# A change to a kernel

A Trainium2 kernel in Tile. Each change is traced through the code before it is run; then its result is given, and at the end why.

## The inputs

From the reference program:

~~~python
D_MODEL = 1024
BATCH = 1
SEQ = 512
DEPTH = 2
N_MIXERS = 2
N_HGRN_LAYERS = (DEPTH + 1) // 2
N_DSA_LAYERS = DEPTH // 2
HGRN_EXPAND = 128
HGRN_HEADS = D_MODEL // HGRN_EXPAND
HGRN_DK = HGRN_EXPAND
HGRN_DV = D_MODEL // HGRN_HEADS
HGRN_CHUNK = 32
ATT_HEADS = 16
ATT_HEAD_DIM = D_MODEL // ATT_HEADS
ATT_KV_HEADS = 2
ATT_GROUP = ATT_HEADS // ATT_KV_HEADS
IDX_HEADS = 8
IDX_HEAD_DIM = 64
TOPK_MAX = 256
Q_BLOCK = 128
DSA_SPLITS = (ATT_HEADS * ATT_HEAD_DIM, ATT_KV_HEADS * ATT_HEAD_DIM, ATT_KV_HEADS * ATT_HEAD_DIM,
              IDX_HEADS * IDX_HEAD_DIM, IDX_HEAD_DIM, IDX_HEADS)
DSA_IN_WIDTH = sum(DSA_SPLITS)
REL_BUCKETS = 32
REL_MAX_DIST = 128
D_FF = 2816
CONV_WIDTH = 3
EPS = 1e-6
NEG_BIG = -1e30
TINY = 1e-30
kernel_name = "hybrid_hgrn2_dsa_convffn_trunk"
_drawn_inputs = setup_inputs
def setup_inputs(seed: int = 0) -> dict:
    key = jax.random.key(seed)
    ks = jax.random.split(key, 16)
    D = D_MODEL
    def dense(k, shape, fan_in):
        return jax.random.normal(k, shape, jnp.float32) * fan_in ** -0.5
    return {
        "x": jax.random.normal(ks[0], (BATCH, SEQ, D), jnp.float32),
        "attn_norm": 1.0 + 0.05 * jax.random.normal(ks[1], (DEPTH, D), jnp.float32),
        "ffn_norm": 1.0 + 0.05 * jax.random.normal(ks[2], (DEPTH, D), jnp.float32),
        "hgrn_w_in": dense(ks[3], (N_HGRN_LAYERS, D, 4 * D), D),
        "hgrn_w_out": dense(ks[4], (N_HGRN_LAYERS, D, D), D),
        "hgrn_gate_norm": 1.0 + 0.05 * jax.random.normal(ks[5], (N_HGRN_LAYERS, HGRN_DV), jnp.float32),
        "hgrn_lower_bounds": 0.1 * jax.random.normal(ks[6], (N_HGRN_LAYERS, D), jnp.float32),
        "dsa_w_in": dense(ks[7], (N_DSA_LAYERS, D, DSA_IN_WIDTH), D),
        "dsa_w_out": dense(ks[8], (N_DSA_LAYERS, D, D), D),
        "rel_bias": 0.1 * jax.random.normal(ks[9], (REL_BUCKETS, ATT_HEADS), jnp.float32),
        "ffn_w_up": dense(ks[10], (DEPTH, D, 2 * D_FF), D),
        "ffn_conv_w": dense(ks[11], (DEPTH, CONV_WIDTH, 2 * D_FF), CONV_WIDTH),
        "ffn_conv_b": 0.01 * jax.random.normal(ks[12], (DEPTH, 2 * D_FF), jnp.float32),
        "ffn_w_down": dense(ks[13], (DEPTH, D_FF, D), D_FF),
        "final_norm": 1.0 + 0.05 * jax.random.normal(ks[14], (D,), jnp.float32),
    }
def setup_inputs(seed=0):
    import zlib
    import numpy as np
    out = dict(_drawn_inputs(seed))
    spreads = {}
    factors = {'rel_bias': 5.201, 'ffn_conv_b': 4.448}
    for name, (base, spread) in spreads.items():
        noise = np.random.default_rng([zlib.crc32(name.encode()), seed]).standard_normal(out[name].shape)
        drawn = base * np.exp(spread * noise) if base else spread * noise
        out[name] = __import__('jax').numpy.asarray(drawn.astype(out[name].dtype))
    for name, factor in factors.items():
        out[name] = (out[name] * factor).astype(out[name].dtype)
    return out
~~~

## The kernel

This version passes the check below. Parts that the changes do not touch are left out, as marked.

~~~python
from contextlib import ExitStack
import concourse.bass as bass
import concourse.tile as tile
from concourse import mybir
from concourse._compat import with_exitstack
from concourse.masks import make_identity
F32 = mybir.dt.float32
F32R = mybir.dt.float32r
BF16 = mybir.dt.bfloat16
U8 = mybir.dt.uint8
AF = mybir.ActivationFunctionType
ALU = mybir.AluOpType
PSUM = bass.MemoryType.PSUM
DRAM = bass.MemoryType.DRAM
P = 128
D = 1024
T = 512
KB = D // P
TT = T // P
EPS = 1e-6
NEG = -1e30
TINY = 1e-30
DFF = 2816
FB = DFF // P
NH = 8
AH = 16
BAND = 384
LEVELS = (4, 8, 16)
REL_BUCKETS = 32
REL_MAX = 128
START, RATE, LEV = 3.8, 0.55, 1.25
@with_exitstack
def trunk(ctx: ExitStack, tc: tile.TileContext, xT, vecs, convs, hgrn_w_in, hgrn_w_out, dsa_w_in, dsa_w_out,
          rel_bias, ffn_w_up, ffn_w_down, c_masks, c_onehot, out, dbg=None, stop=99):
    nc = tc.nc
    dbg = dbg or {}
    ctx.enter_context(tc.manual_schedule(engines={mybir.EngineType.PE}))
    const = ctx.enter_context(tc.tile_pool(name="const", bufs=1))
    wraw = ctx.enter_context(tc.tile_pool(name="wraw", bufs=3))
    wsp = ctx.enter_context(tc.tile_pool(name="wsp", bufs=3))
    ps = ctx.enter_context(tc.tile_pool(name="ps", bufs=8, space=PSUM))
    dram = ctx.enter_context(tc.tile_pool(name="dram", bufs=1, space=DRAM))
    def bank(name):
        return ps.tile([P, 512], F32, name=name, tag="bank")
    def show(key, ap):
        if key in dbg:
            nc.sync.dma_start(dbg[key], ap)
    xp = ctx.enter_context(tc.tile_pool(name="xp", bufs=1))
    hT = xp.tile([P, KB, T], F32, name="hT")
    xh = xp.tile([P, KB, T], F32R, name="xh")
    xl = xp.tile([P, KB, T], F32R, name="xl")
    nrm = ctx.enter_context(tc.tile_pool(name="nrm", bufs=2))
    cols = const.tile([P, 49], F32, name="cols")
    nc.scalar.dma_start(cols, vecs)
    gn_col = cols[:, 48:49]
    ident = const.tile([P, P], F32, name="ident")
    make_identity(nc, ident)
    convc = const.tile([P, 2, 4, 2 * FB], F32, name="convc")
    ones = const.tile([P, 2], F32, name="ones")
    nc.vector.memset(ones, 1.0)
    warm = const.tile([P, 2], F32, name="warm")
    nc.scalar.activation(warm, ones, AF.Exp)
    half = const.tile([P, 4], F32, name="half")
    nc.gpsimd.memset(half, -0.5)
    ones_r = const.tile([P, P], F32R, name="ones_r")
    nc.vector.memset(ones_r.bitcast(F32), 1.0)
    wb = bank("wb")
    for _ in range(8):
        nc.tensor.matmul(wb, ones_r, ones_r[:, None, :].to_broadcast([P, 4, P]), start=True, stop=True)
    rstd_c = const.tile([P, TT], F32, name="rstd_c")
    rstd_r = const.tile([P, T], F32, name="rstd_r")
    far = const.tile([P, AH], F32, name="far")
    sqa = const.tile([P, T], F32, name="sqa")
    Z = dram.tile([AH, P, BAND], F32, name="Z")
    def gain(base, k):
        return cols[:, base + k:base + k + 1]
    def late_constants():
        yield 6.0
        raw = wraw.tile([P, 1024], F32, name="wr", tag="wr")
# ... lines 80 to 82 left out
        for i in range(3):
            nc.vector.tensor_copy(pairs[:, i], mk[:, None, i * 64:i * 64 + 64].to_broadcast([P, TT, 64]))
        nc.scalar.dma_start(convc.rearrange("p l w b -> p (l w b)"), convs)
        nc.scalar.dma_start(far, bass.AP(tensor=rel_bias.tensor, offset=rel_bias.offset + (REL_BUCKETS - 1) * AH,
                                         ap=[[0, P], [1, AH]]))
        rb, oneh = raw[:REL_BUCKETS, 1000:1000 + AH], raw[:REL_BUCKETS, 576:576 + BAND]
        nc.scalar.dma_start(rb, rel_bias)
        nc.scalar.dma_start(oneh, c_onehot)
        yield 6.0
        pz = bank("pz")
        nc.tensor.matmul(pz[:AH, :BAND], rb, oneh, start=True, stop=True)
        bz = mk[:AH, :BAND]
        nc.vector.tensor_copy(bz[:, :256], pz[:AH, :256])
        nc.vector.memset(bz[:, 256:], NEG)
        nc.scalar.dma_start(Z, bz[:, None, :].to_broadcast([AH, P, BAND]))
    def split_gain(base, k):
        nc.scalar.activation(xh[:, k, :], hT[:, k, :], AF.Copy, scale=gain(base, k))
        nc.vector.scalar_tensor_tensor(xl[:, k, :], hT[:, k, :], gain(base, k), xh[:, k, :].bitcast(F32),
                                       op0=ALU.mult, op1=ALU.subtract)
    lo_engine = [nc.vector]
    def split(dst_h, dst_l, src, lo=nc.vector, hi=None):
        if hi:
            hi.tensor_copy(dst_h, src)
        else:
            nc.scalar.activation(dst_h, src, AF.Copy)
        lo.tensor_tensor(dst_l, src, dst_h.bitcast(F32), op=ALU.subtract)
    def wunit(src, nk, n, first=False, dst=None):
        raw = wraw.tile([P, 1024], F32, name="wr", tag="wr")
        rv = raw[:, :nk * n].rearrange("p (k n) -> p k n", k=nk)
        nc.sync.dma_start(rv, src.rearrange("(k p) n -> p k n", p=P))
        if dst:
            hi, lo = (a.rearrange("p a b -> p (a b)") for a in dst)
        else:
            hi = wsp.tile([P, 1024], F32R, name="whi", tag="whi")
            lo = wsp.tile([P, 1024], F32R, name="wlo", tag="wlo")
        split(hi[:, :nk * n], lo[:, :nk * n], raw[:, :nk * n], lo_engine[0], nc.vector if first else None)
        return (hi[:, :nk * n].rearrange("p (k n) -> p k n", k=nk),
                lo[:, :nk * n].rearrange("p (k n) -> p k n", k=nk))
    def mm3(o, ah, al, bh, bl, start, stop):
        nc.tensor.matmul(o, ah, bh, start=start, stop=False)
        nc.tensor.matmul(o, ah, bl, start=False, stop=False)
        nc.tensor.matmul(o, al, bh, start=False, stop=stop)
    def proj_T(w, c0, n=P, hook=None):
        wh, wl = wunit(w[:, c0:c0 + n], KB, n)
        o = bank("pj")
        for k in range(KB):
            mm3(o[:n], wh[:, k, :], wl[:, k, :], xh[:, k, :], xl[:, k, :], k == 0, k == KB - 1)
            yield 0.65
            if hook and k in hook:
                hook[k]()
        return o
    side, done = [], set()
    def add_side(gen, rate=1.0):
        side.append([gen, rate, 0.0])
    def step(e):
        c = next(e[0], None)
        if c is None:
            side.remove(e)
        else:
            e[2] -= c
    def weave(gen):
        for c in gen:
            for e in list(side):
                e[2] += c * e[1]
                while e in side and e[2] > 0:
                    step(e)
    def drain(until=lambda: False):
        while side and not until():
            step(side[0])
            side.append(side.pop(0)) if side else None
    def square(n, pool=None):
        if n == 0:
            nc.scalar.activation(sqa, hT[:, n, :], AF.Square)
        else:
            sq = pool.tile([P, T], F32, name="sq", tag="tmp", bufs=3) if pool else nrm.tile([P, T], F32, name="sq", bufs=1)
            nc.scalar.activation(sq, hT[:, n, :], AF.Square)
            (nc.gpsimd if pool else nc.vector).tensor_tensor(sqa, sqa, sq, op=ALU.add)
    def after_block(base, n):
        if base is not None:
            split_gain(base, n)
        square(n)
        if base is None:
            add_side(turn_out(n))
    def turn_out(n):
        nc.scalar.activation(hT[:, n, :], hT[:, n, :], AF.Copy, scale=gain(40, n))
        yield 4.0 + 1.2 * (n % 4)
        pt = bank("pt")
        for t in range(TT):
            nc.tensor.transpose(pt[:, t * P:(t + 1) * P], hT[:, n, t * P:(t + 1) * P], ident)
        nc.scalar.activation(hT[:, n, :], pt, AF.Copy)
        yield 0.5
    def norm_chain(wait=3.6):
# ... lines 175 to 178 left out
        dg = nrm.tile([P, T], F32, name="sq", bufs=1).rearrange("p (a b) -> p a b", b=P)
        ms = nrm.tile([P, TT], F32, name="ms")
# ... lines 181 to 192 left out
    def rows():
        assert f"rows{len(norms)}" in done
        return rstd_r
    def out_proj(w, nk, bh, bl, base, need=None, pre=(), groups=((0, 4), (4, 2), (6, 1), (7, 1))):
        pre = list(pre)
        for n0, nn in groups:
            acc = [bank("px") for _ in range(nn)]
            step_k = 8 // nn
            for k0 in range(0, nk, step_k):
                kn = min(step_k, nk - k0)
                wh, wl = pre.pop(0) if pre else wunit(w[k0 * P:(k0 + kn) * P, n0 * P:(n0 + nn) * P], kn, nn * P)
                for kk in range(kn):
                    k = k0 + kk
                    if need:
                        need(k)
                    for n in range(nn):
                        mm3(acc[n], wh[:, kk, n * P:(n + 1) * P], wl[:, kk, n * P:(n + 1) * P],
                            bh[:, k, :], bl[:, k, :], k == 0, k == nk - 1)
                        yield 0.65
            for n in range(nn):
                nc.vector.tensor_tensor(hT[:, n0 + n, :], acc[n], hT[:, n0 + n, :], op=ALU.add)
                after_block(base, n0 + n)
    def last_blocks(w, nk, bh, bl):
        parts = []
        for hf in range(2):
# ... lines 218 to 234 left out
    def leave(hf, n, acc, cs):
        h, s2 = hT[:, 6 + n, cs], nrm.tile([P, T], F32, name="sq", bufs=1)[:, :256]
# ... lines 237 to 244 left out
        pt, pq = leaving[hf], leaving["pq", hf]
# ... lines 246 to 254 left out
        ms = nrm.tile([P, TT], F32, name="ms")
# ... lines 256 to 265 left out
    def ffn(l, next_base):
        with tc.tile_pool(name=f"ff{l}", bufs=1) as fp, tc.tile_pool(name=f"fw{l}", bufs=2) as fw:
            ah = fp.tile([P, FB, T], F32R, name="ah")
            al = fp.tile([P, FB, T], F32R, name="al")
            ub = [fp.tile([P, T + 2], F32, name=f"ub{i}") for i in range(4)]
            for u in ub:
                nc.gpsimd.memset(u[:, 0:2], 0.0)
            def conv(o, b, i):
                u = ub[i]
                nc.vector.tensor_tensor(u[:, 2:], o, rows(), op=ALU.mult)
                c = fw.tile([P, T], F32, name="c", bufs=4)
                cc = [convc[:, l, w, b:b + 1] for w in range(4)]
                nc.scalar.activation(c, u[:, 2:], AF.Identity, scale=cc[2], bias=cc[3])
                nc.vector.scalar_tensor_tensor(c, u[:, 1:T + 1], cc[1], c, op0=ALU.mult, op1=ALU.add)
                nc.vector.scalar_tensor_tensor(c, u[:, 0:T], cc[0], c, op0=ALU.mult, op1=ALU.add)
                return c
            def finish(j, pg, pu):
                g = conv(pg, j, (2 * j) % 4)
                nc.scalar.activation(g, g, AF.Silu)
                u = conv(pu, FB + j, (2 * j + 1) % 4)
                nc.vector.tensor_tensor(g, g, u, op=ALU.mult)
                split(ah[:, j, :], al[:, j, :], g)
            def up():
                pend = None
                for j in range(FB):
                    pg = yield from proj_T(ffn_w_up[l], j * P)
                    if pend:
                        finish(*pend)
                    pu = yield from proj_T(ffn_w_up[l], DFF + j * P)
                    pend = (j, pg, pu)
                yield 0
                finish(*pend)
# ... lines 298 to 307 left out
    hg = sh.enter_context(tc.tile_pool(name="hg", bufs=1))
    hw = sh.enter_context(tc.tile_pool(name="hw", bufs=2))
    masks = hg.tile([P, len(LEVELS), P], U8, name="masks")
    pairs = hg.tile([P, 3, TT, 64], U8, name="pairs")
    vN = hg.tile([P, TT, D], F32, name="vN")
    oh = hg.tile([P, NH, T], F32R, name="oh")
    ol = hg.tile([P, NH, T], F32R, name="ol")
    lb_e = hg.tile([P, NH], F32, name="lb_e")
    lb = hg.tile([P, NH], F32, name="lb")
    omlb = hg.tile([P, NH], F32, name="omlb")
    lbr = hg.tile([P, NH], F32, name="lbr")
    bl = cols[:, 32:40]
    def lower_bound():
        nc.vector.tensor_tensor(lb_e, bl, bl, op=ALU.subtract)
        nc.scalar.activation(lb_e, lb_e, AF.Exp)
        nc.vector.reciprocal(lbr, lb_e)
        nc.vector.tensor_tensor(lb_e, lb_e, lbr, op=ALU.mult)
        nc.vector.tensor_tensor(lb, lb_e, lb_e, op=ALU.subtract)
        nc.vector.tensor_scalar(omlb, lb, -1.0, 1.0, op0=ALU.mult, op1=ALU.add)
# ... lines 327 to 362 left out
    def values_out():
        for t in range(TT):
            nc.scalar.activation(vN[:, t, :512], vacc[t], AF.Copy, scale=rstd_c[:, t:t + 1])
    heads = {}
    def fq(h):
        hs = slice(h, h + 1)
        pf = yield from proj_T(w_in, D + h * P)
        f = hw.tile([P, T], F32, name="f", bufs=3)
        k = hw.tile([P, T], F32, name="k", bufs=3)
        def forget():
            fr = hw.tile([P, T], F32, name="fr", tag="tmp", bufs=3)
            nc.vector.tensor_tensor(fr, pf, rows(), op=ALU.mult)
            nc.scalar.activation(f, fr, AF.Sigmoid)
            nc.scalar.activation(k, fr, AF.Sigmoid, scale=-1.0)
            nc.vector.tensor_scalar(f, f, omlb[:, hs], lb[:, hs], op0=ALU.mult, op1=ALU.add)
            nc.vector.tensor_scalar(f, f, TINY, None, op0=ALU.max)
            nc.vector.tensor_scalar(k, k, omlb[:, hs], None, op0=ALU.mult)
            if h == 0:
                values_out()
        pq = yield from proj_T(w_in, h * P, hook={3: forget})
        q = hw.tile([P, T], F32, name="q", bufs=3)
        nc.vector.tensor_tensor(q, pq, rows(), op=ALU.mult)
        heads[h] = [q, f, k]
    def gate(h):
        pg = yield from proj_T(w_in, 3 * D + h * P)
        g = hw.tile([P, T], F32, name="g")
        nc.vector.tensor_tensor(g, pg, rows(), op=ALU.mult)
        gs = hw.tile([P, T], F32, name="gs", tag="tmp", bufs=3)
        nc.scalar.activation(gs, g, AF.Sigmoid)
        nc.gpsimd.tensor_tensor(g, g, gs, op=ALU.mult)
        heads[h].append(g)
    def recur(h):
        q, f, k = heads[h]
        Sd = hw.tile([P, TT, P], F32, name="Sd")
        S1 = hw.tile([P, 2, P], F32, name="S1")
        S2 = hw.tile([P, 2, 256], F32, name="S2")
        qf = hw.tile([P, T], F32, name="qf")
        nc.vector.tensor_tensor(qf, q, f, op=ALU.mult)
        w = [hw.tile([P, T], F32, name=f"w{i}", tag="tmp", bufs=3) for i in range(3)]
        q2, k2, f2 = (a.rearrange("p (n two) -> p n two", two=2) for a in (qf, k, f))
        q4, k4 = (a.rearrange("p (n four) -> p n four", four=4) for a in (qf, k))
        ftree = hw.tile([P, T], F32, name="ftree")
# ... lines 405 to 429 left out
        wp = []
        for i, n in enumerate((512, 512, 256)):
            wh = hw.tile([P, n], F32R, name=f"wh{i}", bufs=1)
            wl = hw.tile([P, n], F32R, name=f"wl{i}", bufs=1)
# ... lines 434 to 452 left out
        while m < T:
# ... lines 454 to 474 left out
            if m in (16, 32):
                kc = hw.tile([P, 256], F32, name="kc")
# ... lines 477 to 505 left out
        sq = hw.tile([P, P], F32, name="sqo")
        so = hw.tile([P, TT], F32, name="so")
# ... lines 508 to 510 left out
        ro = hw.tile([P, TT], F32, name="ro")
        nc.gpsimd.tensor_tensor(ro, so, half, op=ALU.pow)
        y = hw.tile([P, TT, P], F32, name="y")
# ... lines 514 to 518 left out
        pt = bank("pt")
# ... lines 520 to 523 left out
        nc.vector.scalar_tensor_tensor(g, pt, gn_col, g, op0=ALU.mult, op1=ALU.mult)
# ... lines 525 to 539 left out
    def need(k):
        drain(lambda: k in done)
    weave(out_proj(hgrn_w_out[0], KB, oh, ol, 16, need))
    assert not side
    show("oh", oh.bitcast(F32))
    sh.close()
    show("h1", hT)
    if stop <= 1:
        return
    ffn(0, 8)
    show("h2", hT)
    if stop <= 2:
        return
    w_in = dsa_w_in[0]
    O_K, O_V, O_QI = D, D + P, D + 2 * P
    O_KI = O_QI + 512
    with ExitStack() as sx:
        ds_ = sx.enter_context(tc.tile_pool(name="ds", bufs=1))
        bias = ds_.tile([P, AH, T], F32, name="bias")
        qh = ds_.tile([P, KB, T], F32R, name="qh")
        ql = ds_.tile([P, KB, T], F32R, name="ql")
        kh = [ds_.tile([P, T], F32R, name=f"kh{i}") for i in range(2)]
        kl = [ds_.tile([P, T], F32R, name=f"kl{i}") for i in range(2)]
        rows2 = (slice(0, 64), slice(64, 128))
        def stack(b, src, lo):
            a, c = qh[:, b, :], ql[:, b, :]
            top_, bot = rows2
            nc.scalar.activation(a[top_], src[top_], AF.Copy)
            nc.scalar.activation(c[bot], src[bot], AF.Copy)
            lo.tensor_tensor(a[bot], src[top_], a[top_].bitcast(F32), op=ALU.subtract)
            lo.tensor_tensor(c[top_], src[bot], c[bot].bitcast(F32), op=ALU.subtract)
        vh = ds_.tile([P, 3, 2, 192], F32R, name="vh")
        vl = ds_.tile([P, 3, 2, 192], F32R, name="vl")
        vf = ds_.tile([P, 3, 2, 192], F32, name="vf")
        sel = [None] + [ds_.tile([P, (t + 1) * P], BF16, name=f"sel{t}") for t in range(1, TT)]
        identb = ds_.tile([P, P], BF16, name="identb")
        wN = ds_.tile([P, TT, 8], F32, name="wN")
        scs = ds_.tile([P, 9 * P], F32, name="scs")
        sc = [None, scs[:, 7 * P:], scs[:, 4 * P:7 * P], scs[:, :4 * P]]
        m8 = ds_.tile([P, TT, 8], F32, name="m8")
        with ExitStack() as sy:
            iy = sx.enter_context(tc.tile_pool(name="iy", bufs=1))
            ix = sy.enter_context(tc.tile_pool(name="ix", bufs=1))
            ki_h = ix.tile([P, T], F32R, name="ki_h")
            ki_l = ix.tile([P, T], F32R, name="ki_l")
            def scaled(o, n=P, c=1.0):
                tmp = iy.tile([P, T], F32, name="tmp")
                if n < P:
                    nc.vector.tensor_tensor(tmp[:n], o[:n], rows()[:n], op=ALU.mult)
                    return tmp
                nc.scalar.activation(tmp[:n], o[:n], AF.Copy, scale=c)
                nc.gpsimd.tensor_tensor(tmp[:n], tmp[:n], rows()[:n], op=ALU.mult)
                return tmp
            kw = []
            def kw_evac(o):
                tmp = scaled(o, 72)
                for r in (slice(0, 64), slice(64, 128)):
                    nc.scalar.activation(ki_h[r], tmp[:64], AF.Copy)
                nc.vector.tensor_tensor(ki_l[:64], tmp[:64], ki_h[:64].bitcast(F32), op=ALU.subtract)
                nc.vector.tensor_tensor(ki_l[64:], tmp[:64], ki_h[:64].bitcast(F32), op=ALU.subtract)
                kw.append(tmp)
            def kw_weights():
                tmp = kw.pop()
                pw = bank("pw")
                for t in range(TT):
                    nc.tensor.transpose(pw[:, t * 72:(t + 1) * 72], tmp[:72, t * P:(t + 1) * P], ident[:72, :72])
                for t in range(TT):
                    nc.vector.tensor_scalar(wN[:, t, :], pw[:, t * 72 + 64:(t + 1) * 72], 8 ** -0.5 * 64 ** -0.5,
                                            rstd_c[:, t:t + 1], op0=ALU.mult, op1=ALU.mult)
            def setup():
                yield 7.0
                nc.sync.dma_start(bias[:, :, 256:],
                                  bass.AP(tensor=Z.tensor, offset=Z.offset + 127,
                                          ap=[[BAND - 1, P], [P * BAND, AH], [1, 256]]))
                nc.vector.tensor_copy(identb, ident)
                for a in (vh.bitcast(F32), vl.bitcast(F32), vf):
                    nc.gpsimd.memset(a, 0.0)
                for h in range(0, AH, 4):
                    nc.scalar.activation(bias[:, h:h + 4, :256], far[:, h:h + 4, None].to_broadcast([P, 4, 256]), AF.Copy)
                    yield 3.0
            def head_in():
                pk = yield from proj_T(w_in, O_KI, 72)
                for b in range(4):
                    o = yield from proj_T(w_in, O_QI + b * P,
                                          hook=({7: lambda: kw_evac(pk)}, {2: kw_weights}, None, None)[b])
                    lo_engine[0] = nc.gpsimd
                    stack(4 + b, o, nc.vector)
            def dots():
                for t in range(1, TT):
                    w = (t + 1) * P
                    ts_ = slice(t * P, (t + 1) * P)
                    for b in range(4):
                        o = [bank("pi") for _ in range(2)]
                        for r in (slice(0, P), None):
                            for e in range(2):
                                r_ = r or rows2[e]
                                nc.tensor.matmul(o[e][:, :w], (qh, ql)[e][r_, 4 + b, ts_], (ki_h if r else ki_l)[r_, :w],
                                                 start=bool(r), stop=not r)
                        yield 0.22 * (t + 1)
                        for e in range(2):
                            i = 2 * b + e
                            if i == 0:
                                nc.vector.tensor_scalar(sc[t], o[e][:, :w], 0.0, wN[:, t, 0:1],
                                                        op0=ALU.max, op1=ALU.mult)
                            else:
                                r_ = ix.tile([P, T], F32, name="relu", bufs=2)
                                nc.scalar.activation(r_[:, :w], o[e][:, :w], AF.Relu)
                                nc.vector.scalar_tensor_tensor(sc[t], r_[:, :w], wN[:, t, i:i + 1], sc[t],
                                                               op0=ALU.mult, op1=ALU.add)
                    nc.gpsimd.affine_select(sc[t][:, w - P:], sc[t][:, w - P:], pattern=[[-1, P]], base=0,
                                            channel_multiplier=1, compare_op=ALU.is_ge, fill=NEG)
                    done.add(f"sc{t}")
                    if t == 1:
                        add_side(top((1,)), 0.4)
            def top(ts):
                while any(f"sc{t}" not in done for t in ts):
                    yield 0.5
                for r in range(16):
                    for t in ts:
                        nc.vector.max(m8[:, t, :], sc[t])
                    for t in ts:
                        nc.vector.match_replace(sc[t], m8[:, t, :], sc[t], -3e38)
                    yield sum(2 * (0.065 + (t + 1) * P / 960) for t in ts)
                for t in ts:
                    nc.vector.tensor_scalar(sel[t], sc[t], -2e38, NEG, op0=ALU.is_gt, op1=ALU.mult)
                    done.add(f"sel{t}")
                if 3 not in ts:
                    add_side(top((2, 3)), 0.55)
            def k_out(pk):
                tmp = scaled(pk)
                for g in range(2):
                    r, r_ = rows2[g], rows2[1 - g]
                    split(kh[g][r], kl[g][r], tmp[r], nc.gpsimd)
                    nc.scalar.activation(kh[g][r_], kh[g][r].bitcast(F32), AF.Copy)
                    nc.scalar.activation(kl[g][r_], kl[g][r].bitcast(F32), AF.Copy)
            def v_out():
                tmp = kw.pop()
                pt = bank("pt")
                for s in range(TT):
                    nc.tensor.transpose(pt[:, s * P:(s + 1) * P], tmp[:, s * P:(s + 1) * P], ident)
                ptv = pt.rearrange("p (s g c) -> p s g c", s=TT, g=2)
                split(vh[:, :, :, 64:128], vl[:, :, :, 64:128], ptv[:, :3])
                nc.scalar.activation(vf[:, :2, :, 64:128], ptv[:, :2], AF.Copy)
                nc.scalar.activation(vf[:, 2, :, 64:128], ptv[:, 3], AF.Copy)
            def rest_in():
                pk = yield from proj_T(w_in, O_K)
                pv = yield from proj_T(w_in, O_V, hook={3: lambda: k_out(pk)})
                for b in range(KB):
                    lo_engine[0] = nc.vector if b >= 6 else nc.gpsimd
                    o = yield from proj_T(w_in, b * P, hook={3: lambda: kw.append(scaled(pv)), 7: v_out}
                                          if b == 0 else None)
                    tmp = scaled(o, P, 0.125)
                    stack(b, tmp, nc.gpsimd)
                    done.add(f"q{b}")
                done.add("q8")
            add_side(norm_chain())
            add_side(setup())
# ... lines 697 to 699 left out
            for c in rest:
                weave([c])
                if "q1" in done and "sc3" in done:
                    break
        at = sx.enter_context(tc.tile_pool(name="at", bufs=2))
        pth = xh.rearrange("p k t -> p (k t)")
        ptl = xl.rearrange("p k t -> p (k t)")
        p3s = at.tile([P, 1280], F32, name="p3s", bufs=1)
        probs = {}
        def masked(b, e):
            return scs[:, e * T:e * T + T]
        def mask3(b):
            if b < KB and f"m{b}" not in done:
                done.add(f"m{b}")
                for e in range(2):
                    nc.gpsimd.tensor_tensor(masked(b, e), bias[:, 2 * b + e, :], sel[3], op=ALU.add)
        def scores(u):
            hf, b = u
            g = b // 4
            tiles = (2 * hf, 2 * hf + 1)
            if hf == 0:
                pb = [bank("pl") for _ in range(2)]
                ps_ = {(t, e): pb[e][:, t * 256:t * 256 + 256] for t in tiles for e in range(2)}
            else:
                ps_ = {}
            mx = [at.tile([P, 2], F32, name="mx", bufs=6) for e in range(2)]
            L = [[None, None], [None, None]]
            def products(t):
                w = (t + 1) * P
                wp = max(w, 256)
                ts_ = slice(t * P, t * P + P)
                if hf:
                    for e in range(2):
                        ps_[t, e] = bank("pl")
                if t == 3:
                    mask3(b)
                elif t:
                    for e in range(2):
                        nc.tensor.matmul(ps_[t, e][:, :w], identb, sel[t], start=True, stop=False)
                for k_, r in ((kh, None), (kl, rows2)):
                    for e in range(2):
                        r_ = r[e] if r else slice(0, P)
                        nc.tensor.matmul(ps_[t, e][:, :wp], (qh, ql)[e][r_, b, ts_], k_[g][r_, :wp],
                                         start=t in (0, 3) and k_ is kh, stop=k_ is kl)
            def biased(j, t):
                w = (t + 1) * P
                for e in range(2):
                    L[e][j] = at.tile([P, 384 + j * P], F32, name=f"L{j}", bufs=4)
                    nc.vector.tensor_tensor_reduce(L[e][j][:, :w], ps_[t, e][:, :w],
                                                   masked(b, e) if t == 3 else bias[:, 2 * b + e, (3 - t) * P:],
                                                   scale=1.0,
                                                   scalar=-3e38, op0=ALU.add, op1=ALU.max,
                                                   accum_out=mx[e][:, j:j + 1])
            for j, t in enumerate(tiles):
                products(t)
                if hf:
                    biased(j, t)
                yield 1.2 * max(t, 1) / 3
            if hf == 0:
                for j, t in enumerate(tiles):
                    biased(j, t)
            for e in range(2):
                nm = at.tile([P, 2], F32, name="nm", bufs=4)
                sm = at.tile([P, 2], F32, name="sm", bufs=4)
                rs = at.tile([P, 2], F32, name="rs", bufs=4)
                nc.vector.tensor_scalar(nm, mx[e], -1.0, None, op0=ALU.mult)
                for j, t in enumerate(tiles):
                    l = L[e][j][:, :(t + 1) * P]
                    nc.scalar.activation(l, l, AF.Exp, bias=nm[:, j:j + 1], accum_out=sm[:, j:j + 1])
                nc.vector.reciprocal(rs, sm)
                for j, t in enumerate(tiles):
                    l = L[e][j][:, :(t + 1) * P]
                    if t == 3:
                        nc.gpsimd.tensor_tensor(l, l, rs[:, j:j + 1].to_broadcast([P, T]), op=ALU.mult)
                    else:
                        nc.vector.tensor_scalar(l, l, rs[:, j:j + 1], None, op0=ALU.mult)
            probs[u] = L
            if {"sel3", "q8"} <= done:
                later = [c for f, c in units[units.index(u) + 1:] if f]
                mask3(later[0] if later else KB)
        def mixv(u):
            hf, b = u
            kv = b // 4
            L = probs.pop(u)
            ns = 2 * hf + 1
            pf = []
            slots = []
            for e in range(2):
                slot = slots_used[0] % 4 * 768
                slots_used[0] += 1
                slots.append(slot)
                if hf:
                    p3 = p3s[:, 768 + slot // 6:768 + slot // 6 + P]
                else:
                    p3 = p3s[:, e * 384:e * 384 + 384]
                for s0 in range(0, ns + 1, 2):
                    pt = bank("pt")
                    for s in (s0, s0 + 1):
                        for j in range(2):
                            if s < ns or j == 1:
                                c = (s - s0) * 256 + (j * P if s < ns else 0)
                                nc.tensor.transpose(pt[:, c:c + P], L[e][j][:, s * P:(s + 1) * P], ident)
                    n = 256 * min(2, ns - s0)
                    c = slice(slot + s0 * 256, slot + s0 * 256 + n)
                    if hf == 0:
                        nc.scalar.activation(p3, pt[:, :384], AF.Copy)
                    else:
                        split(pth[:, c], ptl[:, c], pt[:, :n])
                        if s0 + 1 == ns:
                            nc.scalar.activation(p3, pt[:, 256:384], AF.Copy)
                    yield 0.4
                pf.append(p3)
            yield None
            o = bank("pav")
            for e in range(2):
                c = slice(64, 192) if e == 0 else slice(0, 128)
                if hf == 0:
                    nc.tensor.matmul(o[:, :256], vf[:, 0, kv, c], pf[e][:, :256], start=e == 0, stop=False)
                    yield 0.43
                else:
                    for s in range(ns):
                        sl = slice(slots[e] + s * 256, slots[e] + s * 256 + 256)
                        mm3(o[:, :256], vh[:, s, kv, c], vl[:, s, kv, c], pth[:, sl], ptl[:, sl],
                            e == 0 and s == 0, False)
                        yield 0.33
                nc.tensor.matmul(o[:, P:256], vf[:, 1 + hf, kv, c], pf[e][:, -P:], start=False, stop=e == 1)
                yield 0.22
            c = slice(hf * 256, hf * 256 + 256)
            split(qh[:, b, c], ql[:, b, c], o[:, :256])
        slots_used = [0]
        units = [(0, b) for b in range(6)]
        for b in range(KB):
            units += [(1, b)] + ([(0, 6 + b)] if b < 2 else [])
        DEPTH = 2
        def attend():
            late = ()
            for i in range(-DEPTH, len(units) + 1):
                if i == 0:
                    yield 5.0
                m = mixv(units[i]) if 0 <= i < len(units) else iter(())
                for c in m:
                    if c is None:
                        break
                    yield c
                if i == len(units) - 1:
                    prefetch()
                if i + DEPTH < len(units):
                    hf, b = units[i + DEPTH]
                    while ("sel3" if hf else "sel1") not in done or f"q{KB if hf else min(b + 2, KB)}" not in done:
                        yield 0.3
                    yield from scores((hf, b))
                yield from late
                late = ()
                if i >= 0 and i < len(units):
                    if units[i][0]:
                        late = m
# ... lines 856 to 858 left out
        def prefetch():
            pre.append(wunit(dsa_w_out[0][:2 * P, :4 * P], 2, 4 * P))
            pre.append(wunit(dsa_w_out[0][2 * P:4 * P, :4 * P], 2, 4 * P))
        att = attend()
        add_side(att, 1.5)
        weave(rest)
        lo_engine[0] = nc.vector
        side[:] = [e for e in side if e[0] is not att]
        weave(att)
        assert not side
        show("oT", qh.bitcast(F32))
        weave(out_proj(dsa_w_out[0], KB, qh, ql, 24, pre=pre))
    show("h3", hT)
    if stop <= 3:
        return
    ffn(1, None)
    drain()
def laid_out(i):
    import numpy as np
    rows = [i["attn_norm"].reshape(-1, P), i["ffn_norm"].reshape(-1, P), i["hgrn_lower_bounds"].reshape(-1, P),
            i["final_norm"].reshape(-1, P), i["hgrn_gate_norm"].reshape(-1, P)]
    conv = np.concatenate([i["ffn_conv_w"], i["ffn_conv_b"][:, None]], 1).reshape(-1, P)
    a = {"xT": i["x"][0].T.reshape(KB, P, T).transpose(1, 0, 2), "vecs": np.concatenate(rows).T, "convs": conv.T}
    for n in ("hgrn_w_in", "hgrn_w_out", "dsa_w_in", "dsa_w_out", "rel_bias", "ffn_w_up", "ffn_w_down"):
        a[n] = i[n]
    return {n: np.ascontiguousarray(v) for n, v in a.items()}
def constants():
    import math
    import numpy as np
    i = np.arange(P)
    masks = np.zeros((P, len(LEVELS), P), np.float32)
    for l, m in enumerate(LEVELS):
        s, t = i[:, None] // m, i[None, :] // m
        masks[:, l, :] = (s % 2 == 0) & (t == s + 1)
# ... lines 893 to 901 left out
    onehot = (bucket[None, :] == np.arange(REL_BUCKETS)[:, None]).astype(np.float32)
    return {"c_masks": masks, "c_onehot": onehot}
def kernel(**inputs):
    import numpy as np
# ... lines 906 to 909 left out
    for name, a in {**laid_out({n: np.asarray(v) for n, v in inputs.items()}), **constants()}.items():
        arrays[f"in_{name}_dram"] = a
        args.append(nc.dram_tensor(f"in_{name}_dram", a.shape, mybir.dt.from_np(a.dtype), kind="ExternalInput").ap())
    args.append(nc.dram_tensor("out_0_dram", (1, T, D), F32, kind="ExternalOutput").ap())
# ... lines 914 to 918 left out
~~~

## The check

Each version is built for the chip and then run in the instruction-level simulator with its race detector on. The run must end, and the outputs must be finite and agree with the reference within bounds. A version can fail by a data race, a semaphore race, a deadlock, NaN or inf, wrong values, a read of memory that it has not written, or a refusal by the build. The simulator fills memory that was never written with NaN and refuses most reads of bytes that still belong to an earlier tile. Tile gives a tile its slot at its first write; tiles of one tag take their slots in the order in which the code first writes them, while other ready work may be reordered; a deadlock over slots is found when the kernel is built.

## Change 1, to the kernel above

~~~diff
--- before.py
+++ after.py
@@ -92,8 +92,8 @@
         pz = bank("pz")
         nc.tensor.matmul(pz[:AH, :BAND], rb, oneh, start=True, stop=True)
         bz = mk[:AH, :BAND]
-        nc.vector.tensor_copy(bz[:, :256], pz[:AH, :256])
-        nc.vector.memset(bz[:, 256:], NEG)
+        nc.vector.tensor_scalar(bz[:, :256], pz[:AH, :256], -1.0, None, op0=ALU.mult)
+        nc.vector.memset(bz[:, 256:], -NEG)
         nc.scalar.dma_start(Z, bz[:, None, :].to_broadcast([AH, P, BAND]))
     def split_gain(base, k):
         nc.scalar.activation(xh[:, k, :], hT[:, k, :], AF.Copy, scale=gain(base, k))
@@ -568,9 +568,7 @@
             nc.scalar.activation(c[bot], src[bot], AF.Copy)
             lo.tensor_tensor(a[bot], src[top_], a[top_].bitcast(F32), op=ALU.subtract)
             lo.tensor_tensor(c[top_], src[bot], c[bot].bitcast(F32), op=ALU.subtract)
-        vh = ds_.tile([P, 3, 2, 192], F32R, name="vh")
-        vl = ds_.tile([P, 3, 2, 192], F32R, name="vl")
-        vf = ds_.tile([P, 3, 2, 192], F32, name="vf")
+        vf = ds_.tile([P, TT, 2, 192], F32, name="vf")
         sel = [None] + [ds_.tile([P, (t + 1) * P], BF16, name=f"sel{t}") for t in range(1, TT)]
         identb = ds_.tile([P, P], BF16, name="identb")
         wN = ds_.tile([P, TT, 8], F32, name="wN")
@@ -612,10 +610,10 @@
                                   bass.AP(tensor=Z.tensor, offset=Z.offset + 127,
                                           ap=[[BAND - 1, P], [P * BAND, AH], [1, 256]]))
                 nc.vector.tensor_copy(identb, ident)
-                for a in (vh.bitcast(F32), vl.bitcast(F32), vf):
-                    nc.gpsimd.memset(a, 0.0)
+                nc.gpsimd.memset(vf, 0.0)
                 for h in range(0, AH, 4):
-                    nc.scalar.activation(bias[:, h:h + 4, :256], far[:, h:h + 4, None].to_broadcast([P, 4, 256]), AF.Copy)
+                    nc.scalar.activation(bias[:, h:h + 4, :256], far[:, h:h + 4, None].to_broadcast([P, 4, 256]),
+                                         AF.Copy, scale=-1.0)
                     yield 3.0
             def head_in():
                 pk = yield from proj_T(w_in, O_KI, 72)
@@ -630,11 +628,10 @@
                     ts_ = slice(t * P, (t + 1) * P)
                     for b in range(4):
                         o = [bank("pi") for _ in range(2)]
-                        for r in (slice(0, P), None):
+                        for k_ in (ki_h, ki_l):
                             for e in range(2):
-                                r_ = r or rows2[e]
-                                nc.tensor.matmul(o[e][:, :w], (qh, ql)[e][r_, 4 + b, ts_], (ki_h if r else ki_l)[r_, :w],
-                                                 start=bool(r), stop=not r)
+                                nc.tensor.matmul(o[e][:, :w], (qh, ql)[e][:, 4 + b, ts_], k_[:, :w],
+                                                 start=k_ is ki_h, stop=k_ is ki_l)
                         yield 0.22 * (t + 1)
                         for e in range(2):
                             i = 2 * b + e
@@ -661,7 +658,7 @@
                         nc.vector.match_replace(sc[t], m8[:, t, :], sc[t], -3e38)
                     yield sum(2 * (0.065 + (t + 1) * P / 960) for t in ts)
                 for t in ts:
-                    nc.vector.tensor_scalar(sel[t], sc[t], -2e38, NEG, op0=ALU.is_gt, op1=ALU.mult)
+                    nc.vector.tensor_scalar(sel[t], sc[t], -2e38, -NEG, op0=ALU.is_gt, op1=ALU.mult)
                     done.add(f"sel{t}")
                 if 3 not in ts:
                     add_side(top((2, 3)), 0.55)
@@ -677,10 +674,7 @@
                 pt = bank("pt")
                 for s in range(TT):
                     nc.tensor.transpose(pt[:, s * P:(s + 1) * P], tmp[:, s * P:(s + 1) * P], ident)
-                ptv = pt.rearrange("p (s g c) -> p s g c", s=TT, g=2)
-                split(vh[:, :, :, 64:128], vl[:, :, :, 64:128], ptv[:, :3])
-                nc.scalar.activation(vf[:, :2, :, 64:128], ptv[:, :2], AF.Copy)
-                nc.scalar.activation(vf[:, 2, :, 64:128], ptv[:, 3], AF.Copy)
+                nc.scalar.activation(vf[:, :, :, 64:128], pt.rearrange("p (s g c) -> p s g c", s=TT, g=2), AF.Copy)
             def rest_in():
                 pk = yield from proj_T(w_in, O_K)
                 pv = yield from proj_T(w_in, O_V, hook={3: lambda: k_out(pk)})
@@ -688,7 +682,7 @@
                     lo_engine[0] = nc.vector if b >= 6 else nc.gpsimd
                     o = yield from proj_T(w_in, b * P, hook={3: lambda: kw.append(scaled(pv)), 7: v_out}
                                           if b == 0 else None)
-                    tmp = scaled(o, P, 0.125)
+                    tmp = scaled(o, P, -0.125)
                     stack(b, tmp, nc.gpsimd)
                     done.add(f"q{b}")
                 done.add("q8")
@@ -702,9 +696,6 @@
                 if "q1" in done and "sc3" in done:
                     break
         at = sx.enter_context(tc.tile_pool(name="at", bufs=2))
-        pth = xh.rearrange("p k t -> p (k t)")
-        ptl = xl.rearrange("p k t -> p (k t)")
-        p3s = at.tile([P, 1280], F32, name="p3s", bufs=1)
         probs = {}
         def masked(b, e):
             return scs[:, e * T:e * T + T]
@@ -722,7 +713,7 @@
                 ps_ = {(t, e): pb[e][:, t * 256:t * 256 + 256] for t in tiles for e in range(2)}
             else:
                 ps_ = {}
-            mx = [at.tile([P, 2], F32, name="mx", bufs=6) for e in range(2)]
+            mn = [at.tile([P, 2], F32, name="mn", bufs=6) for e in range(2)]
             L = [[None, None], [None, None]]
             def products(t):
                 w = (t + 1) * P
@@ -736,10 +727,9 @@
                 elif t:
                     for e in range(2):
                         nc.tensor.matmul(ps_[t, e][:, :w], identb, sel[t], start=True, stop=False)
-                for k_, r in ((kh, None), (kl, rows2)):
+                for k_ in (kh, kl):
                     for e in range(2):
-                        r_ = r[e] if r else slice(0, P)
-                        nc.tensor.matmul(ps_[t, e][:, :wp], (qh, ql)[e][r_, b, ts_], k_[g][r_, :wp],
+                        nc.tensor.matmul(ps_[t, e][:, :wp], (qh, ql)[e][:, b, ts_], k_[g][:, :wp],
                                          start=t in (0, 3) and k_ is kh, stop=k_ is kl)
             def biased(j, t):
                 w = (t + 1) * P
@@ -748,50 +738,35 @@
                     nc.vector.tensor_tensor_reduce(L[e][j][:, :w], ps_[t, e][:, :w],
                                                    masked(b, e) if t == 3 else bias[:, 2 * b + e, (3 - t) * P:],
                                                    scale=1.0,
-                                                   scalar=-3e38, op0=ALU.add, op1=ALU.max,
-                                                   accum_out=mx[e][:, j:j + 1])
+                                                   scalar=3e38, op0=ALU.add, op1=ALU.min,
+                                                   accum_out=mn[e][:, j:j + 1])
             for j, t in enumerate(tiles):
                 products(t)
                 if hf:
                     biased(j, t)
-                yield 1.2 * max(t, 1) / 3
+                yield (0.47, 0.66, 0.87, 0.92)[t]
             if hf == 0:
                 for j, t in enumerate(tiles):
                     biased(j, t)
+            sm = at.tile([P, 2, 2], F32, name="sm", bufs=4)
+            rs = at.tile([P, 2, 2, 64], F32, name="rs", bufs=4)
             for e in range(2):
-                nm = at.tile([P, 2], F32, name="nm", bufs=4)
-                sm = at.tile([P, 2], F32, name="sm", bufs=4)
-                rs = at.tile([P, 2], F32, name="rs", bufs=4)
-                nc.vector.tensor_scalar(nm, mx[e], -1.0, None, op0=ALU.mult)
                 for j, t in enumerate(tiles):
                     l = L[e][j][:, :(t + 1) * P]
-                    nc.scalar.activation(l, l, AF.Exp, bias=nm[:, j:j + 1], accum_out=sm[:, j:j + 1])
-                nc.vector.reciprocal(rs, sm)
-                for j, t in enumerate(tiles):
-                    l = L[e][j][:, :(t + 1) * P]
-                    if t == 3:
-                        nc.gpsimd.tensor_tensor(l, l, rs[:, j:j + 1].to_broadcast([P, T]), op=ALU.mult)
-                    else:
-                        nc.vector.tensor_scalar(l, l, rs[:, j:j + 1], None, op0=ALU.mult)
-            probs[u] = L
+                    nc.scalar.activation(l, l, AF.Exp, bias=mn[e][:, j:j + 1], scale=-1.0, accum_out=sm[:, j, e:e + 1])
+            nc.vector.reciprocal(rs, sm[:, :, :, None].to_broadcast([P, 2, 2, 64]))
+            probs[u] = L, rs
             if {"sel3", "q8"} <= done:
                 later = [c for f, c in units[units.index(u) + 1:] if f]
                 mask3(later[0] if later else KB)
         def mixv(u):
             hf, b = u
             kv = b // 4
-            L = probs.pop(u)
+            L, rs = probs.pop(u)
             ns = 2 * hf + 1
-            pf = []
-            slots = []
+            n = (ns + 1) * 256
+            px = at.tile([P, 2, n], F32, name=f"px{hf}", bufs=2)
             for e in range(2):
-                slot = slots_used[0] % 4 * 768
-                slots_used[0] += 1
-                slots.append(slot)
-                if hf:
-                    p3 = p3s[:, 768 + slot // 6:768 + slot // 6 + P]
-                else:
-                    p3 = p3s[:, e * 384:e * 384 + 384]
                 for s0 in range(0, ns + 1, 2):
                     pt = bank("pt")
                     for s in (s0, s0 + 1):
@@ -799,34 +774,24 @@
                             if s < ns or j == 1:
                                 c = (s - s0) * 256 + (j * P if s < ns else 0)
                                 nc.tensor.transpose(pt[:, c:c + P], L[e][j][:, s * P:(s + 1) * P], ident)
-                    n = 256 * min(2, ns - s0)
-                    c = slice(slot + s0 * 256, slot + s0 * 256 + n)
-                    if hf == 0:
-                        nc.scalar.activation(p3, pt[:, :384], AF.Copy)
-                    else:
-                        split(pth[:, c], ptl[:, c], pt[:, :n])
-                        if s0 + 1 == ns:
-                            nc.scalar.activation(p3, pt[:, 256:384], AF.Copy)
-                    yield 0.4
-                pf.append(p3)
+                    if s0 + 1 == ns:
+                        nc.tensor.transpose(pt[:, 384:], rs[:, e].rearrange("p a b -> p (a b)"), ident)
+                    nc.scalar.activation(px[:, e, s0 * 256:s0 * 256 + 512], pt, AF.Copy)
+                    yield 0.45
             yield None
             o = bank("pav")
             for e in range(2):
                 c = slice(64, 192) if e == 0 else slice(0, 128)
-                if hf == 0:
-                    nc.tensor.matmul(o[:, :256], vf[:, 0, kv, c], pf[e][:, :256], start=e == 0, stop=False)
+                for s in range(ns):
+                    nc.tensor.matmul(o[:, :256], vf[:, s, kv, c], px[:, e, s * 256:s * 256 + 256],
+                                     start=e == 0 and s == 0, stop=False)
                     yield 0.43
-                else:
-                    for s in range(ns):
-                        sl = slice(slots[e] + s * 256, slots[e] + s * 256 + 256)
-                        mm3(o[:, :256], vh[:, s, kv, c], vl[:, s, kv, c], pth[:, sl], ptl[:, sl],
-                            e == 0 and s == 0, False)
-                        yield 0.33
-                nc.tensor.matmul(o[:, P:256], vf[:, 1 + hf, kv, c], pf[e][:, -P:], start=False, stop=e == 1)
+                nc.tensor.matmul(o[:, P:256], vf[:, ns, kv, c], px[:, e, n - 256:n - P], start=False, stop=e == 1)
                 yield 0.22
             c = slice(hf * 256, hf * 256 + 256)
-            split(qh[:, b, c], ql[:, b, c], o[:, :256])
-        slots_used = [0]
+            on = at.tile([P, 2, P], F32, name="on", bufs=2)
+            nc.vector.tensor_tensor(on, o[:, :256].rearrange("p (a b) -> p a b", b=P), px[:, :, n - P:], op=ALU.mult)
+            split(qh[:, b, c], ql[:, b, c], on.rearrange("p a b -> p (a b)"))
         units = [(0, b) for b in range(6)]
         for b in range(KB):
             units += [(1, b)] + ([(0, 6 + b)] if b < 2 else [])
~~~

### Trace

1. Hunks in order.
   - `late_constants`: `bz` is written negated, and its tail is filled with `-NEG`.
   - `ds` pool: `vh` and `vl` go, and `vf` grows to `[P, TT, 2, 192]`.
   - `setup`: one memset of `vf`; the `far` copy into `bias` takes `scale=-1.0`.
   - `dots`: the second matmul uses all 128 rows of `ki_l`.
   - `top`: `sel` holds `-NEG`.
   - `v_out`: one copy into `vf`.
   - `rest_in`: q scale becomes -0.125.
   - `at` pool: `p3s`, `pth` and `ptl` go.
   - `scores`: `mn` by min, full-row `kl`, new `sm` `[P,2,2]` and `rs` `[P,2,2,64]`, normalisation removed, `probs` carries `rs`.
   - `mixv`: new `px0`/`px1`, a transpose of `rs`, fp32 products, new `on` before `split`.

2. Is the sign carried through everywhere? q is times -0.125, so PSUM holds minus the logit. `bias` is negated in both parts: columns 256 and up come from the negated Z, and the first 256 from `far` with `scale=-1.0`. Elements picked by `match_replace` sit at -3e38, so `is_gt` gives 0 for them and 1 for the rest, times +1e30. `op1=ALU.min` from 3e38 gives minus the row maximum, and `Exp(scale=-1.0, bias=mn)` is exp(logit - max). A masked element gives exp(-1e30), which is 0. The `affine_select` fill stays `NEG`, but it acts on index scores, which are not negated. Signs agree.

3. Are the extra rows of `ki_l` and `kl` written? `kw_evac` writes `ki_l[:64]` and `ki_l[64:]`. `k_out` writes `kl[g][r]` by `split` and `kl[g][r_]` by a Copy. Both halves exist, and the added product is low times low: with `qh` holding high over low of one head, and `ql` low over high of the other, the sum is (high+low)·(high+low). This is sound.

4. `vf`: the memset covers all of `[P,4,2,192]`, then `v_out` writes columns 64:128 of all four key tiles from the 512 columns of `pt`. Slice 64:192 gives v then zeros; slice 0:128 gives zeros then v. Each head therefore lands on its own 64 output partitions. No printed line still names `vh` or `vl`.

5. `rs` is indexed `[P, j, e, 64]`, since `sm[:, j, e:e+1]` is the accumulator output. `mixv` reads `rs[:, e]`, whose first index is j: does this mix heads with query tiles? The transpose of `rs[:, e]` has rows 0-63 for head 0 and 64-127 for head 1, for query tile j = e. It lands in `px[:, e, n-P:]`. The final multiply pairs `o` viewed as (a, b), a being the query tile, with `px[:, a, n-P:]`. The axes match, so this closes as correct.

6. Column arithmetic in `mixv`. For hf=0, ns=1 and n=512: s=0 fills columns 0 and 128, s=1 fills 256, and `rs` fills 384. All 512 columns are written before the Copy to `px[:, e, 0:512]`. For hf=1, ns=3 and n=1024: s0=0 fills four blocks; s0=2 fills s=2 at 0 and 128, s=3 at 256, and `rs` at 384. The last product reads 256:384 or 768:896, key tile `ns`. The bounds hold. Operands are fp32 on both sides, and `on` has one PSUM input, which VectorE may take.

7. Does it still fit in SBUF? Tile gives each tag `bufs` slots, so the pools live together in attention are summed, in bytes per partition.
   - `const`: cols 224, ident 512, convc 1408, ones, warm and half 96, ones_r 512, rstd_c 32, rstd_r 2048, far 64, sqa 2048; 6944.
   - `wraw`: 3 × 4096 = 12288. `wsp`: 6 × 4096 = 24576.
   - `xp`: 3 × 16384 = 49152.
   - `nrm`, printed tiles only: sq 2048 and ms 64; 2112.
   - `ds`: bias 32768, qh and ql 32768, kh and kl 8192, vf 6144, sel 2304, identb 256, wN 128, scs 4608, m8 128; 87296.
   - `iy`: tmp 2048. It is entered on `sx`, so it stays open; `ix` closes with `sy`.
   - `at`: mn 192, L0 6144, L1 8192, sm 128, rs 4 × 1024 = 4096, px0 2 × 4096 = 8192, px1 2 × 8192 = 16384, on 2 × 1024 = 2048; 45376.

   Total: 6944 + 12288 + 24576 + 49152 + 2112 + 87296 + 2048 + 45376 = 229792.

8. Against which limit? The Trainium skill (SBUF) gives 224 KiB active per partition, 229376 bytes, and about 208 KiB, 212992 bytes, once the DMA-descriptor scratch is taken off. The total passes the usable size by 16800 bytes, and even the bare 224 KiB by 416.

9. Is the count itself trustworthy? The old version checks it. Its `at` held mx 192, L 14336, nm, sm and rs 384, p3s 5120, that is 20032. Its `ds` had 13824 for the three v tiles in place of 6144, that is 94976. The old total is 229792 - 25344 + 7680 = 212128, which fits under 212992 with 864 bytes to spare. So the sum agrees with the passing code, and growth of 17664 bytes has no room.

10. Could sharing rescue it? If `px0` and `px1` shared one tag of maximum size, 8192 bytes would go, leaving 221600, still over 212992. The hidden lines of `norm_chain` and `leave` can only add tiles to `nrm`. `xh` and `xl`, no longer used as scratch, belong to `xp` and stay allocated throughout, since `xp` is entered on `ctx`.

11. Remaining places, briefly. `probs[u] = L, rs` with `DEPTH = 2` keeps about three units of `rs` live against four bufs. `px` has two slots per kind, each read through its own unit's products and final multiply. The bank count per unit does not rise. The left-out lines of `attend` are not judged.

12. Weighing: arithmetic, layout and written bytes hold up; the space does not. The new `px1` tiles replace scratch that lived in `xh`/`xl`, `rs` grows and `on` is added, and allocation of the `at` pool should overflow the partition on every schedule. The forecast is a refusal by the build for lack of SBUF space.

Verdict before the run: the build refuses it (chance of passing: 6 in 100).

### Result

The version was refused by the build.

~~~text
ValueError: Not enough space for pool "at" with 44.3125 kb per partition, max_allocated=0 in MemoryType.SB. There was 27.75 kb per partition left
  Pool allocated at kernel.py:698
  line 880, in kernel: trunk(tc, *args)
~~~

## Trying a fix

Steps 7 and 8 found it: pool "at" totals 45376 bytes, the message's 44.3125 kb, while 27.75 kb, 28416 bytes, is left. The repair must free 16960 bytes: `px1` returns to idle `xh` and `xl`, releasing 16384; one slot of `on` releases 1024.

~~~diff
--- before.py
+++ after.py
@@ -697,4 +697,6 @@
                     break
         at = sx.enter_context(tc.tile_pool(name="at", bufs=2))
+        pxh = xh.rearrange("p k t -> p (k t)")
+        pxl = xl.rearrange("p k t -> p (k t)")
         probs = {}
         def masked(b, e):
@@ -766,5 +768,9 @@
             ns = 2 * hf + 1
             n = (ns + 1) * 256
-            px = at.tile([P, 2, n], F32, name=f"px{hf}", bufs=2)
+            if hf:
+                a = b // 2 % 2 * 2 * n
+                px = (pxh, pxl)[b % 2][:, a:a + 2 * n].bitcast(F32).rearrange("p (e n) -> p e n", e=2)
+            else:
+                px = at.tile([P, 2, n], F32, name="px0", bufs=2)
             for e in range(2):
                 for s0 in range(0, ns + 1, 2):
@@ -790,5 +796,5 @@
                 yield 0.22
             c = slice(hf * 256, hf * 256 + 256)
-            on = at.tile([P, 2, P], F32, name="on", bufs=2)
+            on = at.tile([P, 2, P], F32, name="on", bufs=1)
             nc.vector.tensor_tensor(on, o[:, :256].rearrange("p (a b) -> p a b", b=P), px[:, :, n - P:], op=ALU.mult)
             split(qh[:, b, c], ql[:, b, c], on.rearrange("p a b -> p (a b)"))
~~~

Pool "at" drops to 27968 bytes, 448 under what is left. Units with hf=1 start only after `q8`, when every projection reading `xh` and `xl` is already issued, and four regions rotate by `b` while about two units are live. The single `on` is read by `split` before its next write. The remaining risks are the F32 view of F32R tiles, the left-out lines of `attend`, and numerical faults that the refusal hid; they look small. Chance of passing: 85 in 100.

The patched version was refused by the build.

~~~text
DOES NOT COMPILE: [INTERNAL_ERROR] [NCC_INLA001] Unhandled exception with message: === BIR verification failed ===
Reason: Instruction output is consumed by FP32r matmult I-145 but is not rounded to FP32r
Instruction: I-6396
Opcode: Activation
Instruction Source: (Activation: I-6396)Source Kernel "kernel:"File "kernel.py",line 785
Output index: 0
Argument AP:
Access Pattern: [[4096,128],[1,512]]
Offset: 0
Memory Location: {xh_75}@SB<0,76704>(128x16384)#Internal DebugInfo: <xh_75||[128, 8, 512]>
[cut]
~~~

### A second try, on top of the first

The space refusal is gone; the first diagnosis held, but its patch fell short in where it put `px1`. The message, cut after its first frames, names location `xh_75`, an Activation at line 785 writing 512 elements at offset 0, and FP32r matmult I-145, which consumes that location. That writer is the Copy of `pt` into `px`, whose bitcast made the output F32, so it does not round. The same would follow for `xl`. Rounding would drop the low parts that the fp32 products keep. A repair needs F32 locations of their own within the reserved bytes. Tags `whi` and `wlo` have three 4096-byte slots each, and every projection has been issued by `q8`. One F32 tile per head `e` of 1024 elements fits each slot, so the final multiply is done once per query tile.

~~~diff
--- before.py
+++ after.py
@@ -697,6 +697,4 @@
                     break
         at = sx.enter_context(tc.tile_pool(name="at", bufs=2))
-        pxh = xh.rearrange("p k t -> p (k t)")
-        pxl = xl.rearrange("p k t -> p (k t)")
         probs = {}
         def masked(b, e):
@@ -769,8 +767,10 @@
             n = (ns + 1) * 256
             if hf:
-                a = b // 2 % 2 * 2 * n
-                px = (pxh, pxl)[b % 2][:, a:a + 2 * n].bitcast(F32).rearrange("p (e n) -> p e n", e=2)
+                pxa = wsp.tile([P, 1024], F32, name="pxa", tag="whi")
+                pxb = wsp.tile([P, 1024], F32, name="pxb", tag="wlo")
+                px = (pxa, pxb)
             else:
-                px = at.tile([P, 2, n], F32, name="px0", bufs=2)
+                px0 = at.tile([P, 2, n], F32, name="px0", bufs=2)
+                px = (px0[:, 0, :], px0[:, 1, :])
             for e in range(2):
                 for s0 in range(0, ns + 1, 2):
@@ -783,5 +783,5 @@
                     if s0 + 1 == ns:
                         nc.tensor.transpose(pt[:, 384:], rs[:, e].rearrange("p a b -> p (a b)"), ident)
-                    nc.scalar.activation(px[:, e, s0 * 256:s0 * 256 + 512], pt, AF.Copy)
+                    nc.scalar.activation(px[e][:, s0 * 256:s0 * 256 + 512], pt, AF.Copy)
                     yield 0.45
             yield None
@@ -790,12 +790,13 @@
                 c = slice(64, 192) if e == 0 else slice(0, 128)
                 for s in range(ns):
-                    nc.tensor.matmul(o[:, :256], vf[:, s, kv, c], px[:, e, s * 256:s * 256 + 256],
+                    nc.tensor.matmul(o[:, :256], vf[:, s, kv, c], px[e][:, s * 256:s * 256 + 256],
                                      start=e == 0 and s == 0, stop=False)
                     yield 0.43
-                nc.tensor.matmul(o[:, P:256], vf[:, ns, kv, c], px[:, e, n - 256:n - P], start=False, stop=e == 1)
+                nc.tensor.matmul(o[:, P:256], vf[:, ns, kv, c], px[e][:, n - 256:n - P], start=False, stop=e == 1)
                 yield 0.22
             c = slice(hf * 256, hf * 256 + 256)
             on = at.tile([P, 2, P], F32, name="on", bufs=1)
-            nc.vector.tensor_tensor(on, o[:, :256].rearrange("p (a b) -> p a b", b=P), px[:, :, n - P:], op=ALU.mult)
+            for j in range(2):
+                nc.vector.tensor_tensor(on[:, j, :], o[:, j * P:(j + 1) * P], px[j][:, n - P:n], op=ALU.mult)
             split(qh[:, b, c], ql[:, b, c], on.rearrange("p a b -> p (a b)"))
         units = [(0, b) for b in range(6)]
~~~

The Copy now writes F32 tiles read only by fp32 products and the final multiply, so no FP32r consumer remains. Pool "at" stays at 27968 bytes and `wsp` does not grow. About two units are live against three slots. `prefetch` asks for two more slots per tag, and its second must wait for the delayed products of the unit before; those need no new slot, so they should drain. Left-out lines of `attend` and hidden value faults remain the risk. Chance of passing: 83 in 100.

The patched version passed the check.

The run confirms that pool "at" fits and that no FP32r product consumes the F32 writes; it was not run on a chip. The patch cures the fault for the check and keeps the change's fp32 products. It gives up the second slot of `on`, lets `px` compete with `prefetch` for `whi` and `wlo` slots, and splits the final multiply in two. The second try's "those need no new slot" holds for `whi` and `wlo` alone: after `yield None`, `mixv` still takes a new bank for `pav` and the single slot of `on`, and the second `prefetch` unit must wait for the final multiply too, since it also reads `px`. No run tested the single slot of `on` alone.

## Why change 1 failed

A pool's whole reservation must fit in what the pools still open leave; the message states that rule. Before the change the large transposed probabilities had no storage of their own, since `pth` and `ptl` were views of `xh` and `xl`. Dropping `vh`, `vl` and `p3s` does not pay for `px`.

The first try showed a second rule, stated by its message: a computed output, here that of an Activation, must be rounded to FP32r if an FP32r product consumes its location. The old kernel kept to it because `split` wrote `pth` and `ptl` as F32R. An F32 view is not refused in every writer: the old kernel passed with memsets through `ones_r.bitcast(F32)`, `vh.bitcast(F32)` and `vl.bitcast(F32)`. Separate F32 tiles that only share a tag's slots with F32R tiles passed the check.

On a chip. The build refuses this version, so no program exists and nothing reaches a chip.

The trace in hindsight. The forecast was right, and steps 7 and 8 decided it: the trace's total for `at` is exactly the message's. The other pools sum to 184416 bytes there; with the message's 28416 left that makes 212832, 160 bytes under the 212992 that step 8 took as the limit. On that footing the excess is 16960 where step 8 has 16800, and step 9's 864 spare bytes become 704; neither changes the outcome. The skill page gives step 8's limit only as about 208 KiB. Step 11 leaves `attend`'s hidden lines unjudged. The refusal settled space alone; the sign and column work of steps 2 to 6 was first run in the patched version, which passed with the per-head products and the multiply rewritten for separate tiles.

To carry over. When a change replaces scratch that aliased an existing tile with new pool tiles, sum every tag times its `bufs` for all pools open at that point, and check whether the old storage is really freed. Before reusing that storage, check that the new writer's dtype suits every product that reads the same tile.
